# adaLN transformer block with attention, window pooling and a gated convolutional feed-forward

A Trainium2 kernel in Tile, and a series of changes to it. Each change is traced through the code, then its result is given.

The first phase modulates and normalises blocks of 256 tokens, projects them, applies rope and window pooling, and stores transposed queries and keys, the values and the pooled mix to DRAM scratch. The second phase runs 32 attention units (four query chunks, eight heads): `gen_max` finds row maxima, `gen_unit` accumulates numerator and denominator in two PSUM banks, and the output projection is added to `x`. The third phase handles three token parts: `gen_up` forms seven block products per hidden tile, `gen_gate` applies the three-tap convolution and gating, and `down` adds the down products into `ys`. Matrix operands are split into a rounded F32R half and a remainder, and three of the four cross products are kept. Python generators are stepped against each other to set program order; slots per tag and generated semaphores order all engines and DMAs.

## The kernel

This version passes the check below. Parts that the changes do not touch are left out, as marked.

~~~python
from contextlib import ExitStack
import numpy as np
import concourse.bass as bass
import concourse.tile as tile
from concourse import mybir
from concourse.masks import make_identity
from concourse._compat import with_exitstack
F32 = mybir.dt.float32
F32R = mybir.dt.float32r
BF16 = mybir.dt.bfloat16
AF = mybir.ActivationFunctionType
ALU = mybir.AluOpType
AX = mybir.AxisListType
PSUM = bass.MemoryType.PSUM
P = 128
T = 2048
D = 1024
KD = D // P
NH = 8
HD = 64
NKV = 2
NG = 4
D_FF = 2816
NF = D_FF // P
EPS = 1e-6
BT = 256
NB = T // BT
QC = 512
NC = T // QC
NKT = T // P
HT = 1024
SL = 342
def step(gen, n=1):
    for _ in range(n):
        try:
            next(gen)
        except StopIteration:
            return False
    return True
def drain(gen):
    for _ in gen:
        pass
@with_exitstack
def hybrid_block(ctx: ExitStack, tc: tile.TileContext, x, c, w_ada, b_ada, norm1_g, w_in,
# ... lines 45 to 47 left out
    V, S, G, PE, SP = nc.vector, nc.scalar, nc.gpsimd, nc.tensor, nc.sync
# ... lines 49 to 54 left out
    def rows(v):
        return v.rearrange("(a p) -> a p", p=P)
# ... lines 57 to 65 left out
    const = ctx.enter_context(tc.tile_pool(name="const", bufs=1))
    ident = const.tile([P, P], F32, name="ident")
    make_identity(nc, ident)
    identr = const.tile([P, P], F32R, name="identr")
    V.tensor_copy(out=identr, in_=ident)
    ones = const.tile([P, P], F32, name="ones")
    G.memset(ones, 1.0)
    onesz = const.tile([P, 192], F32, name="onesz")
    G.memset(onesz, 0.0)
    G.memset(onesz[:, 64:128], 1.0)
    onesr = const.tile([P, 192], F32R, name="onesr")
    V.tensor_copy(out=onesr, in_=onesz)
    mhalf = const.tile([P, 16], F32, name="mhalf")
    G.memset(mhalf, -0.5)
    cols = const.tile([P, 256], F32, name="cols")
    mod_c = const.tile([P, 4, KD], F32, name="mod_c")
    CC, CB, CN1, CN2, CPS, CCB, CW = 0, 8, 56, 64, 72, 76, 128
    def wcol(tap, j):
        n = tap * 44 + j
        return cols[:, CW + n:CW + n + 1] if n < 128 else cols[:, 120 + n - 128:121 + n - 128]
    def rstd_of(pool, ss, n, inv):
        r = pool.tile([P, n], F32, tag=f"rstd{n}", name="rstd", bufs=2)
        G.tensor_scalar(out=r, in0=ss, scalar1=inv, scalar2=EPS, op0=ALU.mult, op1=ALU.add)
        G.tensor_tensor(out=r, in0=r, in1=mhalf[:, 0:n], op=ALU.pow)
        return r
    with tc.tile_pool(name="p1", bufs=1) as p1, \
            tc.tile_pool(name="ps1", bufs=1, space=PSUM) as ps1:
        wi_hi, wi_lo = ([p1.tile([P, KD, n], F32R, name=f"wi_{nm}{n}") for n in (768, 512)]
                        for nm in ("hi", "lo"))
        def wcols(w, c0, n):
            return w[0][:, :, c0:c0 + n] if c0 < 768 else w[1][:, :, c0 - 768:c0 - 768 + n]
        rows_c = p1.tile([P, 2, BT], F32, tag="hf", name="rows_c", bufs=2)[0:8, 0, 0:P]
        SP.dma_start(out=rows_c, in_=rows(c[0]))
        tpc = ps1.tile([P, 512], F32, tag="tp", name="tpcc", bufs=2)
        PE.transpose(out=tpc[:, 0:8], in_=rows_c, identity=ident[0:8, 0:8])
        cact = const.tile([P, KD], F32, name="cact")
        S.activation(out=cact, in_=tpc[:, 0:8], func=AF.Silu)
        rows_a = p1.tile([P, P], F32, tag="rows", name="rows_a", bufs=2)
# ... lines 104 to 111 left out
        rows_b = p1.tile([P, P], F32, tag="rows", name="rows_b", bufs=2)
        SP.dma_start(out=rows_b, in_=cw[0:128])
        tp = ps1.tile([P, 512], F32, tag="tp", name="tpc", bufs=2)
# ... lines 115 to 117 left out
        g10 = p1.tile([P, 10, HD], F32, name="g10")
        qkrow = p1.tile([P, P], F32, tag="rows", name="qkrow", bufs=2)[0:1, :]
        SP.dma_start(out=qkrow[:, 0:64], in_=q_norm_g.unsqueeze(0))
        SP.dma_start(out=qkrow[:, 64:128], in_=k_norm_g.unsqueeze(0))
        gq = ps1.tile([P, 512], F32, tag="tp", name="gq", bufs=2)
# ... lines 123 to 125 left out
        def big(tag):
            t = p1.tile([P, KD, BT], F32R, tag=tag, name=f"big_{tag}", bufs=2).bitcast(F32)
            t = t.rearrange("p k t -> p (k t)")
            return [t[:, 0:D], t[:, D:2 * D]]
        def small(tag, shape, dtype=F32R, bufs=1):
            t = p1.tile(shape, dtype, tag=tag, name=f"small_{tag}", bufs=bufs)
            if dtype is F32R:
                t = t.bitcast(F32)
            if len(shape) == 3:
                t = t.rearrange("p a b -> p (a b)")
            elif len(shape) == 4:
                t = t.rearrange("p a b c -> p (a b c)")
            return t[:, 0:D]
        BG = V
        def gen_acc(sec, acc, stage, ahead=2, eng=V):
            was = []
            def load(k):
                if k < KD:
                    was.append(stage())
                    SP.dma_start(out=was[k], in_=w_ada[k * P:(k + 1) * P, sec * D:(sec + 1) * D])
# ... lines 146 to 157 left out
        def mod_col(sec, slot, acc):
            ps = ps1.tile([P, 512], F32, tag="pu", name=f"mc{sec}", bufs=2)
            for j in range(KD):
                PE.matmul(ps[:, j:j + 1], acc[:, j * P:(j + 1) * P], ones[:, 0:1], start=True, stop=True)
            tc.keep_in_program_order(
                V.tensor_tensor(out=mod_c[:, slot], in0=ps[:, 0:KD],
                                in1=cols[:, CB + 8 * sec:CB + 8 * sec + 8], op=ALU.add))
        def mod_scale(slot, cn):
            V.scalar_tensor_tensor(out=mod_c[:, slot], in0=mod_c[:, slot], scalar=1.0,
                                   in1=cols[:, cn:cn + 8], op0=ALU.add, op1=ALU.mult)
        def new_acc(sec):
            return p1.tile([P, D], F32, tag="macc", name=f"macc{sec}", bufs=1)
        def stage():
            return p1.tile([P, D], F32, tag="stage", name="stage", bufs=2)
        def gen_col(sec, slot, cn=None):
            acc = new_acc(sec)
            yield from gen_acc(sec, acc, stage, eng=BG)
            for _ in range(4):
                yield
            mod_col(sec, slot, acc)
            if cn is not None:
                mod_scale(slot, cn)
            yield
        def gen_row(sec, slot):
# ... lines 182 to 187 left out
            for n in range(2):
                ps = ps1.tile([P, 512], F32, tag="pu", name=f"mr{sec}_{n}", bufs=2)
# ... lines 190 to 198 left out
            for i, k in enumerate(ks):
# ... lines 200 to 206 left out
                wh = p1.tile([P, D], F32R, tag="woh", name=f"woh{k}", bufs=1)
# ... lines 208 to 213 left out
        def gen_h(b):
            xns = []
            for t in range(2):
                tok = b * BT + t * P
                xt = p1.tile([P, D], F32, tag="xt", name=f"xt{tok}", bufs=3)
                SP.dma_start(out=xt, in_=x[tok:tok + P])
                junk = p1.tile([P, D], BF16, tag="junk", name=f"junk{tok}", bufs=1)
                ss = p1.tile([P, 1], F32, tag="ss", name=f"ss{tok}", bufs=2)
# ... lines 222 to 226 left out
            h_hi = p1.tile([P, KD, BT], F32R, tag="h_hi", name=f"h_hi{b}", bufs=2)
            h_lo = p1.tile([P, KD, BT], F32R, tag="h_lo", name=f"h_lo{b}", bufs=2)
            hts[b] = (h_hi, h_lo)
            for kp in range(KD // 2):
                tp = ps1.tile([P, 2, BT], F32, tag="tp", name=f"tp{b}_{kp}", bufs=2)
                hf = p1.tile([P, 2, BT], F32, tag="hf", name=f"hf{b}_{kp}", bufs=2)
# ... lines 233 to 250 left out
        def stage_a():
            it[0] += 1
            return bufs_a[(it[0] - 1) % len(bufs_a)]
# ... lines 254 to 272 left out
        wp_hi = p1.tile([P, NG, P], F32R, name="wp_hi")
        wp_lo = p1.tile([P, NG, P], F32R, name="wp_lo")
# ... lines 275 to 278 left out
        edge = p1.tile([P, NG, 16], F32, name="edge")
# ... lines 280 to 287 left out
        UW = BT + 24
        RB = 0
        prev_u = [None] * NG
        def gen_u(b, us):
            h_hi, h_lo = hts[b]
            last = b == NB - 1
            for g in range(NG):
                u = p1.tile([P, UW], F32, tag=f"u{g}", name=f"u{b}_{g}", bufs=2 + g // 2)
# ... lines 296 to 301 left out
                ps = ps1.tile([P, 512], F32, tag="pu", name=f"pu{b}_{g}", bufs=2)
# ... lines 303 to 312 left out
        def gen_qkv(b, t, chains):
# ... lines 314 to 316 left out
            pa = ps1.tile([P, 512], F32, tag="pq", name=f"pa{tok}", bufs=3)
            pb = ps1.tile([P, 512], F32, tag="pq", name=f"pb{tok}", bufs=3)
# ... lines 319 to 325 left out
            raw = p1.tile([P, 10, HD], F32, tag="raw", name=f"raw{tok}", bufs=2)
            rf = raw.rearrange("p h d -> p (h d)")
            S.copy(out=rf[:, 0:384], in_=pa[:, 0:384])
            S.copy(out=rf[:, 384:640], in_=pb[:, 0:256])
            vst = p1.tile([P, NKV, P], F32R, tag="vst", name=f"vst{tok}", bufs=2)
            for a in range(NKV):
                pv = pb[:, 256 + 64 * a:320 + 64 * a]
                vh = vst[:, a, 64 - 64 * a:128 - 64 * a]
                S.copy(out=vh, in_=pv)
                V.tensor_tensor(out=vst[:, a, 64 * a:64 * a + 64], in0=pv, in1=vh.bitcast(F32),
                                op=ALU.subtract)
            SP.dma_start(out=v_scr[tok:tok + P], in_=vst.bitcast(F32))
            cs_t = p1.tile([P, 2, HD], F32, tag="rope", name=f"rope{tok}", bufs=2)
            SP.dma_start(out=cs_t, in_=rope[tok:tok + P])
            chains.append((b, tok, raw, cs_t))
        def gen_rope(b, tok, raw, cs_t, res):
            E = V if b >= RB else G
            t1 = p1.tile([P, 10, HD], F32, tag="t1", name=f"t1{tok}", bufs=1)
            S.activation(out=t1, in_=raw, func=AF.Square)
            V.tensor_tensor(out=raw, in0=raw, in1=g10, op=ALU.mult)
            yield
            ss = p1.tile([P, 10], F32, tag="ss10", name=f"ss10{tok}", bufs=2)
            V.tensor_reduce(out=ss, in_=t1, axis=AX.X, op=ALU.add)
            r = rstd_of(p1, ss, 10, 1.0 / HD)
            yield
            yield
            V.tensor_tensor(out=raw, in0=raw, in1=r.unsqueeze(2).broadcast_to([P, 10, HD]), op=ALU.mult)
            yield
            sn = cs_t[:, 1].rearrange("p (x y i) -> p x y i", x=2, y=2)
            for y in range(2):
                for ax in range(2):
                    o_ = t1.rearrange("p h (x y i) -> p h x y i", x=2, y=2)[:, :, ax, y]
                    i_ = raw.rearrange("p h (x y i) -> p h x y i", x=2, y=2)[:, :, ax, 1 - y]
                    E.tensor_tensor(out=o_, in0=i_, in1=sn[:, ax, y].unsqueeze(1).broadcast_to([P, 10, 16]),
                                    op=ALU.mult)
            E.tensor_tensor(out=raw, in0=raw, in1=cs_t[:, 0].unsqueeze(1).broadcast_to([P, 10, HD]),
                            op=ALU.mult)
            yield
            yield
            V.tensor_tensor(out=raw, in0=raw, in1=t1, op=ALU.add)
            khl = p1.tile([P, NKV, 4, HD], F32R, tag="khl", name=f"khl{tok}", bufs=1)
            for i in range(2):
                S.copy(out=khl[:, :, i], in_=raw[:, 8:10])
            V.tensor_tensor(out=khl[:, :, 2], in0=raw[:, 8:10], in1=khl[:, :, 0].bitcast(F32),
                            op=ALU.subtract)
            S.copy(out=khl[:, :, 3], in_=ones.rearrange("p (a d) -> p a d", a=2))
            yield
            qhl = p1.tile([P, NH, 2, HD], F32R, tag="qhl", name=f"qhl{tok}", bufs=1)
            S.copy(out=qhl[:, :, 0], in_=raw[:, 0:8])
            V.tensor_tensor(out=qhl[:, :, 1], in0=raw[:, 0:8], in1=qhl[:, :, 0].bitcast(F32),
                            op=ALU.subtract)
            res.append((tok, qhl, khl))
            yield
        def gen_tr(tok, qhl, khl):
            for _ in range(4):
                yield
            tr = ps1.tile([P, 4, P], F32R, tag="tr", name=f"trk{tok}", bufs=1)
            for a in range(NKV):
                for i in range(2):
                    PE.transpose(out=tr[:, 2 * i + a],
                                 in_=khl[:, a, 2 * i:2 * i + 2].rearrange("p a d -> p (a d)"),
                                 identity=identr)
                    yield
            kst = p1.tile([P, 2 * NKV, P], F32, tag="kst", name=f"kst{tok}", bufs=1)
            S.copy(out=kst, in_=tr.bitcast(F32))
            SP.dma_start(out=k_scr[:, :, :, tok:tok + P].rearrange("i a p t -> p (i a) t"), in_=kst)
            if tok >= T - BT:
                qst = stage().rearrange("p (h t) -> p h t", t=P)
            else:
                qst = p1.tile([P, NH, P], F32, tag="qst", name=f"qst{tok}", bufs=1)
            for hb in range(2):
                tr = ps1.tile([P, 4, P], F32R, tag="tr", name=f"tr{tok}_{hb}", bufs=1)
                for h in range(4):
                    PE.transpose(out=tr[:, h], in_=qhl[:, hb * 4 + h].rearrange("p a d -> p (a d)"),
                                 identity=identr)
                    yield
                S.copy(out=qst[:, hb * 4:hb * 4 + 4], in_=tr.bitcast(F32))
            SP.dma_start(out=q_scr[:, :, tok:tok + P].rearrange("h p t -> p h t"), in_=qst)
        def windows(b, us):
            last = b == NB - 1
            nout = BT + (8 if last else 0)
            L = 16 + BT + (8 if last else 0)
            res = []
            for g in range(NG):
# ... lines 410 to 412 left out
                for lev in range(g + 1):
                    sh = 1 << lev
                    dst = p1.tile([P, UW], F32, tag=f"win{lev % 2}", name=f"win{b}_{g}_{lev}", bufs=1)
# ... lines 416 to 418 left out
                pf = p1.tile([P, 264], F32, tag="pf", name=f"pf{b}_{g}", bufs=1)
# ... lines 420 to 431 left out
                ph = p1.tile([P, 264], F32R, tag="ph", name=f"ph{b}_{g}", bufs=2)
                pl = p1.tile([P, 264], F32R, tag="pl", name=f"pl{b}_{g}", bufs=2)
# ... lines 434 to 438 left out
        def gen_mix(b, us):
            nout = BT + (8 if b == NB - 1 else 0)
            t0 = b * BT
            mst = [p1.tile([P, NG, 264], F32R, tag=f"mst{i}", name=f"mst{b}_{i}", bufs=1) for i in range(2)]
# ... lines 443 to 446 left out
            for g in range(NG):
# ... lines 448 to 452 left out
                ps = ps1.tile([P, 512], F32, tag="pu", name=f"pm{b}_{g}", bufs=2)
# ... lines 454 to 464 left out
        def chain(*gens):
            for g in gens:
                yield from g
# ... lines 468 to 519 left out
    with tc.tile_pool(name="po", bufs=1, side="right", reuse_waits="tile") as po, \
            tc.tile_pool(name="ps2", bufs=1, space=PSUM, reuse_waits="tile") as ps2:
        ctx2 = ExitStack()
        ctx4 = ExitStack()
        pw = ctx4.enter_context(tc.tile_pool(name="pw", bufs=1, side="right", reuse_waits="tile"))
        px = ctx2.enter_context(tc.tile_pool(name="px", bufs=1, side="right", reuse_waits="tile"))
        p2 = ctx2.enter_context(tc.tile_pool(name="p2", bufs=1, reuse_waits="tile"))
        kA = p2.tile([P, NKV, T], F32R, name="kA")
        kB = p2.tile([P, NKV, T], F32R, name="kB")
        vt = p2.tile([P, NKT, 5 * HD], F32R, name="vt")
        p2.tile([P, QC], F32, tag="att", name="att_place", bufs=1)
        wo = [[pool.tile([P, 4, D], F32R, name=f"wo{half}_{i}") for i in range(2)]
              for half, pool in ((0, po), (1, pw))]
        def load_kv(a):
            for t0, t1 in ((0, T - BT), (T - BT, T)):
                for i, m in enumerate((kA, kB)):
                    G.dma_start(out=m[:, a, t0:t1], in_=k_scr[i, a, :, t0:t1])
                G.dma_start(out=vt[:, t0 // P:t1 // P, 192 * a:192 * a + P],
                            in_=v_scr[t0:t1, a].rearrange("(n p) d -> p n d", p=P))
        def load_wo(half):
            for i, m in enumerate(wo[half]):
                G.dma_start(out=m, in_=wo_scr[i, half * 4 * P:(half + 1) * 4 * P].rearrange(
                    "(k p) n -> p k n", p=P))
        V.tensor_copy(out=vt[:, :, 128:192], in_=ones[:, 0:64].unsqueeze(1).broadcast_to([P, NKT, 64]))
        units = [(c_, h) for c_ in range(NC) for h in range(NH)]
        NU = len(units)
        qtiles = {}
        def load_q(u):
            if u >= NU:
                return
            c_, h = units[u]
            qa = p2.tile([P, QC], F32R, tag="qa", name=f"qa{u}", bufs=3)
            qb = p2.tile([P, QC], F32R, tag="qb", name=f"qb{u}", bufs=3)
            cs = slice(c_ * QC, (c_ + 1) * QC)
            G.dma_start(out=qa, in_=q_scr[h, :, cs])
            G.dma_start(out=qb[0:64], in_=q_scr[h, 0:64, cs])
            qtiles[u] = (qa, qb)
        def gen_max(u):
# ... lines 558 to 560 left out
            mx = p2.tile([P, 4, 4], F32, tag="mx", name=f"mx{u}", bufs=2)
            for jq in range(16):
                for j, qt in ((jq // 4, jq % 4) if u == 0 else (jq % 4, jq // 4),):
                    ps = ps2.tile([P, 512], F32, tag="mx", name=f"pmx{u}_{qt}_{j}", bufs=2)
                    PE.matmul(ps, qa[:, qt * P:(qt + 1) * P], kA[:, a, j * 512:(j + 1) * 512],
                              start=True, stop=True)
                    V.tensor_reduce(out=mx[:, qt, j:j + 1], in_=ps, axis=AX.X, op=ALU.max)
                    yield
            nm = p2.tile([P, 4], F32R, tag="nm", name=f"nm{u}", bufs=2)
            V.tensor_reduce(out=nm, in_=mx, axis=AX.X, op=ALU.max, negate=True)
            row = ps2.tile([P, 512], F32, tag="mx", name=f"row{u}", bufs=2)
            yield
            for qt in range(4):
                PE.matmul(row[0:1, qt * P:(qt + 1) * P], nm[:, qt:qt + 1], identr, start=True, stop=True)
            S.copy(out=qb[64:65, :], in_=row[0:1, :])
            yield
        att = {}
        open_units = {}
        ONE_PE = 2
        E1, E2 = V, G
        def gen_unit(u):
            c_, h = units[u]
            a = h // 4
            qa, qb = qtiles.pop(u)
            acc = p2.tile([P, QC], F32, tag="acc", name=f"acc{u}", bufs=1)
            A = ps2.tile([P, 512], F32, tag="A", name=f"A{u}", bufs=1)
            B = ps2.tile([P, 512], F32, tag="B", name=f"B{u}", bufs=1)
            o64 = slice(64 * a, 64 * a + P)
            pend = []
            first = []
            def pv(kt, ph, pl):
                PE.matmul(A, vt[:, kt, 192 * a:192 * a + P], ph, start=kt == 0, stop=kt == NKT - 1)
                PE.matmul(B, vt[:, kt, 64 + 64 * a:192 + 64 * a], pl, start=kt == 0, stop=False)
                if kt >= NKT - ONE_PE:
                    PE.matmul(B, onesr[:, o64], ph, start=False, stop=False)
            for kt in range(NKT):
                ks = slice(kt * P, (kt + 1) * P)
                s = ps2.tile([P, 512], F32, tag="S", name=f"S{u}_{kt}", bufs=3)
                PE.matmul(s, kA[:, a, ks], qa, start=True, stop=False)
                PE.matmul(s, kB[0:65, a, ks], qb[0:65], start=False, stop=True)
                ph = p2.tile([P, QC], F32R, tag="ph", name=f"ph{u}_{kt}", bufs=4)
                pl = p2.tile([P, QC], F32R, tag="pl", name=f"pl{u}_{kt}", bufs=3)
                S.activation(out=ph, in_=s, func=AF.Exp, scale=0.125)
                S.activation(out=s, in_=s, func=AF.Exp, scale=0.125)
                V.tensor_tensor(out=pl, in0=s, in1=ph.bitcast(F32), op=ALU.subtract)
                if kt == 1:
                    G.tensor_tensor(out=acc, in0=first[0].bitcast(F32), in1=ph.bitcast(F32), op=ALU.add)
                elif 1 < kt < NKT - ONE_PE:
                    G.tensor_tensor(out=acc, in0=acc, in1=ph.bitcast(F32), op=ALU.add)
                first.append(ph)
                pend.append((kt, ph, pl))
                if len(pend) > 2:
                    pv(*pend.pop(0))
                yield
            while pend:
                pv(*pend.pop(0))
                yield
            PE.matmul(B, onesz[:, o64], acc, start=False, stop=True)
            dr = slice(64 * a, 64 * a + 64)
            rr = slice(64 - 64 * a, 128 - 64 * a)
            r0 = 64 - 64 * a
            o1 = p2.tile([P, QC], F32, tag="o1", name=f"o1{u}", bufs=1)
            rb = p2.tile([P, QC], F32, tag="rb", name=f"rb{u}", bufs=1)
            rc = p2.tile([P, 4], F32, tag="rc", name=f"rc{u}", bufs=2)
            S.copy(out=o1[dr], in_=A[rr])
            S.copy(out=o1[r0:r0 + 1], in_=B[r0:r0 + 1])
            V.tensor_tensor(out=o1[dr], in0=A[dr], in1=o1[dr], op=ALU.add)
            V.tensor_tensor(out=o1[dr], in0=B[dr], in1=o1[dr], op=ALU.add)
            if u == NU - 1:
                V.reciprocal(out=o1[r0:r0 + 1], in_=o1[r0:r0 + 1])
                open_units[u] = (o1, o1[r0:r0 + 1], dr)
                yield
                return
            SP.dma_start(out=r_scr[u, 0], in_=o1[r0:r0 + 1])
            SP.dma_start(out=rc, in_=r_scr[u, 0].rearrange("o (p i) -> (o p) i", i=4))
            V.reciprocal(out=rc, in_=rc)
            SP.dma_start(out=r_scr[u, 1].rearrange("o (p i) -> (o p) i", i=4), in_=rc)
            SP.dma_start(out=rb[dr], in_=r_scr[u, 1].broadcast_to([64, QC]))
            open_units[u] = (o1, rb, dr)
            yield
        def finish(u):
            c_, h = units[u]
            o1, rb, dr = open_units.pop(u)
            if u == NU - 1:
                row, rb = rb, ps2.tile([P, 512], F32, tag="A", name="rb_last", bufs=1)
                PE.matmul(rb, ones[64 - dr.start:65 - dr.start, :], row, start=True, stop=True)
            if h == 0:
                pool = po if c_ % 2 else px
                att[c_] = pool.tile([P, 4, QC], F32R, tag="atth", name=f"atth{c_}", bufs=1), \
                    pool.tile([P, 4, QC], F32R, tag="attl", name=f"attl{c_}", bufs=1)
            if h % 2 == 0:
                att["f"] = p2.tile([P, QC], F32, tag="att", name=f"att{u}", bufs=1)
# ... lines 653 to 655 left out
            E = V if u == NU - 1 else E1
            E.tensor_tensor(out=at[lo:lo + 64], in0=o1[dr], in1=rb[dr], op=ALU.mult)
            if h % 2 == 1:
                S.copy(out=ah[:, h // 2], in_=at)
                E = V if u == NU - 1 else E2
                E.tensor_tensor(out=al[:, h // 2], in0=at, in1=ah[:, h // 2].bitcast(F32),
                                op=ALU.subtract)
        def load_mix(c_):
            cs = slice(c_ * QC, (c_ + 1) * QC)
            src = []
            for i in range(2):
                m = pw.tile([P, NG, QC], F32R, tag=f"mix{i}", name=f"mix{i}_{c_}", bufs=1)
                G.dma_start(out=m, in_=mix_scr[i, :, :, cs].rearrange("g p t -> p g t"))
                src.append(m)
            return src
        def gen_half(ps, src, half, t, n, start, stop):
            (sh, sl), (wh, wl) = src, wo[half]
            ts_, ns = slice(t * P, (t + 1) * P), slice(n * 512, (n + 1) * 512)
            i = 0
            for k in range(4):
                for l_, r_ in ((sh, wh), (sh, wl), (sl, wh)):
                    PE.matmul(ps, l_[:, k, ts_], r_[:, k, ns], start=start and i == 0, stop=stop and i == 11)
                    i += 1
                    yield
        def gen_out(c_, half, wait=0):
# ... lines 681 to 686 left out
            for t in range(4):
                tok = c_ * QC + t * P
                for n in range(2):
                    ns = slice(n * 512, (n + 1) * 512)
                    x1 = px.tile([P, 512], F32, tag="x1", name=f"x1{tok}_{n}_{half}", bufs=2)
                    SP.dma_start(out=x1, in_=x[tok:tok + P, ns] if half == 1 else x1_scr[tok:tok + P, ns])
                    ps = ps2.tile([P, 512], F32, tag="misc", name=f"po{tok}_{n}_{half}", bufs=1)
# ... lines 694 to 696 left out
        def gen_ln2(t, x1, junk, hts, bank, stat, wait):
            tok = t * P
            ss = stat.tile([P, 1], F32, tag="ss2", name=f"ss2{tok}", bufs=2)
# ... lines 700 to 717 left out
        def ln2_early(t):
            xt = pw.tile([P, NG, QC], F32R, tag="mix0", name=f"lx{t}", bufs=1)
            ht = pw.tile([P, NG, QC], F32R, tag="mix1", name=f"lh{t}", bufs=1)
            xt = xt.bitcast(F32).rearrange("p g t -> p (g t)")
            ht = ht.bitcast(F32).rearrange("p g t -> p (g t)")
            SP.dma_start(out=xt[:, 0:D], in_=x1_scr[t * P:(t + 1) * P])
            yield from gen_ln2(t, xt[:, 0:D], lambda: xt[:, D:2 * D], lambda q: ht[:, q * 512:(q + 1) * 512],
                               lambda nm: ps2.tile([P, 512], F32, tag="misc", name=nm, bufs=1), p2, LW)
        LW = (4, 4)
        tails = []
        def gen_tail_pool(tags, mix):
            for tag, bufs in tags:
                t, n = divmod(len(tails), 2)
                ps = ps2.tile([P, 512], F32, tag=tag, name=f"pt{t}_{n}", bufs=bufs)
                tails.append(ps)
                yield from gen_half(ps, mix, 1, t, n, True, False)
        mix3 = []
        def gen_first():
            mix3.extend(load_mix(NC - 1))
            for _ in range(12):
                yield
            yield from gen_tail_pool((("misc", 1), ("mx", 2), ("mx", 2)), mix3)
# ... lines 740 to 752 left out
        FU = 1
# ... lines 754 to 787 left out
        pa = ctx3.enter_context(tc.tile_pool(name="pa", bufs=1, reuse_waits="tile"))
        PARTS = ((0, 640, 322), (640, 768, 386), (1408, 640, 322))
        OPS = ("b11", "t2", "b21", "t3", "t1", "t4", "b22")
        def raw4(name):
            return pa.tile([P, D], F32, tag="raw4", name=name, bufs=4)
        def raw2(name):
            return pa.tile([P, 512], F32, tag="raw2", name=name, bufs=3)
        def gen_ops(p, res):
# ... lines 796 to 798 left out
            for nm in OPS:
                t[nm] = tuple(pa.tile([P, 4, 386], F32R, tag=f"{nm}{i}", name=f"{nm}{i}_{p}", bufs=1)
                              for i in range(2))
            lo = max(o0 - 1, 0)
            hi = min(o0 - 1 + 2 * N, T)
            c0 = lo - (o0 - 1)
            c1 = hi - (o0 - 1)
            for k in range(4):
                hb = []
                for kh in range(2):
                    kk = 4 * kh + k
                    r = raw4(f"hb{p}_{k}_{kh}")[:, 0:2 * N]
                    SP.dma_start(out=r[:, c0:c1], in_=h2_scr[kk, :, lo:hi])
                    S.activation(out=r[:, c0:c1], in_=r[:, c0:c1], func=AF.Identity,
                                 scale=mod_c[:, 3, kk:kk + 1], bias=mod_c[:, 2, kk:kk + 1])
                    if c0:
                        G.memset(r[:, 0:c0], 0.0)
                    if c1 < 2 * N:
                        G.memset(r[:, c1:2 * N], 0.0)
                    hb.append(r)
                    yield
                b11, b12, b21, b22 = hb[0][:, 0:N], hb[0][:, N:2 * N], hb[1][:, 0:N], hb[1][:, N:2 * N]
                def split(nm, src):
                    h_, l_ = t[nm][0][:, k, 0:N], t[nm][1][:, k, 0:N]
                    if p == 0 and nm in ("t1", "t3"):
                        V.tensor_copy(out=h_, in_=src)
                    else:
                        pin(S.copy(out=h_, in_=src))
                    pin(V.tensor_tensor(out=l_, in0=src, in1=h_.bitcast(F32), op=ALU.subtract))
                t1 = raw2(f"t1_{p}_{k}")[:, 0:N]
# ... lines 829 to 846 left out
        def gen_w(p, j, res):
# ... lines 848 to 857 left out
            E = V if (p, j) == (0, 0) else G
            def split(nm, src):
                h_ = pv.tile([P, 4, P], F32R, tag="whi", name=f"wh_{nm}{p}_{j}", bufs=7)
                l_ = pv.tile([P, 4, P], F32R, tag="wlo", name=f"wl_{nm}{p}_{j}", bufs=7)
                hf, lf = h_.rearrange("p k f -> p (k f)"), l_.rearrange("p k f -> p (k f)")
                S.copy(out=hf, in_=src)
                eng = V if E is V or PARTS[p][1] < 768 and nm in ("s3", "s4") else G
                eng.tensor_tensor(out=lf, in0=src, in1=hf.bitcast(F32), op=ALU.subtract)
                w[nm] = (h_, l_)
# ... lines 867 to 887 left out
        TW = ((1, 4), (1, 2), (1, 2), (1, 2))
        def gen_tail_att():
            src = att.pop(NC - 1)
            for t in range(4):
                tok = (NC - 1) * QC + t * P
                x1 = pv.tile([P, D], F32, tag=f"y{t}", name=f"x1{tok}", bufs=1)
# ... lines 894 to 903 left out
        def bank(nm):
            if ps3:
                return ps3[0].tile([P, 512], F32, tag="py", name=nm, bufs=3)
            return ps2.tile([P, 512], F32, tag="S", name=nm, bufs=3)
# ... lines 908 to 914 left out
        pv = ctx3.enter_context(tc.tile_pool(name="pv", bufs=1, reuse_waits="tile"))
# ... lines 916 to 923 left out
    with tc.tile_pool(name="p3", bufs=1, reuse_waits="tile") as p3, \
            tc.tile_pool(name="ps3", bufs=1, space=PSUM, reuse_waits="tile") as ps3_:
        ps3.append(ps3_)
        def gen_wd(p, j, n, tag=""):
            src = p3.tile([P, 512], F32, tag="wds", name=f"wds{p}_{j}_{n}", bufs=2)
            SP.dma_start(out=src, in_=w_down[j * P:(j + 1) * P, n * 512:(n + 1) * 512])
            yield
            shape = [P, 4, P] if tag else [P, 512]
            pool = pv if tag else p3
            h_ = pool.tile(shape, F32R, tag=tag + "hi" if tag else "wdh", name=f"wdh{p}_{j}_{n}", bufs=7 if tag else 3)
            l_ = pool.tile(shape, F32R, tag=tag + "lo" if tag else "wdl", name=f"wdl{p}_{j}_{n}", bufs=7 if tag else 3)
            if tag:
                h_, l_ = (m.rearrange("p a b -> p (a b)") for m in (h_, l_))
            S.copy(out=h_, in_=src)
            eng = V if PARTS[p][1] < 768 else G
            eng.tensor_tensor(out=l_, in0=src, in1=h_.bitcast(F32), op=ALU.subtract)
            wds[(p, j, n)] = (h_, l_)
            yield
        G1, O0, O1, O2 = 2, 0, 1, 2
        PROD = (("1", "a11", "b11"), ("6", "s2", "t2"), ("2", "a12", "b21"), ("7", "s3", "t3"),
                ("5", "s1", "t1"), ("4", "a22", "t4"), ("3", "s4", "b22"))
        def gen_up(p, j, kmajor, res):
            o0, no, N = PARTS[p]
            w = wres.pop((p, j))
            o = ops[p]
            ug = p3.tile([P, 772], F32, tag="ug", name=f"ug{p}_{j}", bufs=1)
            uv = p3.tile([P, 772], F32, tag="uv", name=f"uv{p}_{j}", bufs=1)
            p1s = p3.tile([P, 386], F32, tag="p1s", name=f"p1s{p}_{j}", bufs=1)[:, 0:N]
            w1 = p3.tile([P, 386], F32, tag="w1", name=f"w1{p}_{j}", bufs=1)[:, 0:N]
            w7 = p3.tile([P, 386], F32, tag="w7", name=f"w7{p}_{j}", bufs=1)[:, 0:N]
            res.append((p, j, ug, uv))
            def bank(i):
                py = kmajor and i < 2
                return ps3_.tile([P, 512], F32, tag="py" if py else "pp", name=f"pp{PROD[i][0]}{p}_{j}",
                                bufs=3 if py else 5)[:, 0:N]
            def prod(ps, i, k):
                (ah, al), (bh, bl) = w[PROD[i][1]], o[PROD[i][2]]
                for m, (l_, r_) in enumerate(((ah, bh), (ah, bl), (al, bh))):
                    mm = PE.matmul(ps, l_[:, k], r_[:, k, 0:N], start=k == 0 and m == 0, stop=k == 3 and m == 2)
                    if kmajor:
                        tc.keep_in_program_order(mm)
                    yield
            def add(i, ps):
                if i == 0:
                    S.copy(out=p1s, in_=ps)
                elif i == 1:
                    V.tensor_tensor(out=w1, in0=ps, in1=p1s, op=ALU.add)
                elif i == 2:
                    V.tensor_tensor(out=ug[:, 0:N], in0=ps, in1=p1s, op=ALU.add)
                elif i == 3:
                    V.tensor_tensor(out=w7, in0=ps, in1=w1, op=ALU.add)
                elif i == 4:
                    V.tensor_tensor(out=uv[:, N:2 * N], in0=ps, in1=w7, op=ALU.add)
                    V.tensor_tensor(out=w1, in0=ps, in1=w1, op=ALU.add)
                elif i == 5:
                    V.tensor_tensor(out=uv[:, 0:N], in0=w7, in1=ps, op=ALU.subtract)
                else:
                    V.tensor_tensor(out=ug[:, N:2 * N], in0=ps, in1=w1, op=ALU.add)
            if kmajor:
                banks = [bank(i) for i in range(7)]
                for k in range(4):
                    for i in range(7):
                        yield from prod(banks[i], i, k)
                for i in range(7):
                    add(i, banks[i])
            else:
                for i in range(7):
                    ps = bank(i)
                    for k in range(4):
                        yield from prod(ps, i, k)
                    add(i, ps)
        def gen_gate(p, j, ug, uv):
            o0, no, N = PARTS[p]
            ac = []
            for gv, u in ((0, ug), (1, uv)):
                fj = gv * NF + j
                t_ = p3.tile([P, 768], F32, tag=f"ac{gv}", name=f"ac{gv}{p}_{j}", bufs=1)[:, 0:no]
                S.activation(out=t_, in_=u[:, 1:1 + no], func=AF.Identity,
                             scale=wcol(1, fj), bias=cols[:, CCB + fj:CCB + fj + 1])
                yield
                V.scalar_tensor_tensor(out=t_, in0=u[:, 0:no], scalar=wcol(0, fj), in1=t_,
                                       op0=ALU.mult, op1=ALU.add)
                yield
                V.scalar_tensor_tensor(out=t_, in0=u[:, 2:2 + no], scalar=wcol(2, fj), in1=t_,
                                       op0=ALU.mult, op1=ALU.add)
                if gv == 0:
                    S.activation(out=t_, in_=t_, func=AF.Silu)
                yield
                ac.append(t_)
            ag, av = ac
            V.tensor_tensor(out=ag, in0=ag, in1=av, op=ALU.mult)
            gh = p3.tile([P, 768], F32R, tag="gh", name=f"gh{p}_{j}", bufs=2)[:, 0:no]
            gl = p3.tile([P, 768], F32R, tag="gl", name=f"gl{p}_{j}", bufs=2)[:, 0:no]
            S.copy(out=gh, in_=ag)
            yield
            V.tensor_tensor(out=gl, in0=ag, in1=gh.bitcast(F32), op=ALU.subtract)
            gres[(p, j)] = (gh, gl)
            yield
        def down(p, js, n, t):
            ns = slice(n * 512, (n + 1) * 512)
            ts_ = slice(t * P, (t + 1) * P)
            ps = ps3_.tile([P, 512], F32, tag="py", name=f"py{p}_{js[0]}_{t}_{n}", bufs=3)
            i = 0
            for j in js:
                (gh, gl), (dh, dl) = gres[(p, j)], wds[(p, j, n)]
                for l_, r_ in ((gh, dh), (gh, dl), (gl, dh)):
                    PE.matmul(ps, l_[:, ts_], r_, start=i == 0, stop=i == 3 * len(js) - 1)
                    i += 1
            if js[0] == 0:
                S.copy(out=ys[t][:, ns], in_=ps)
            else:
                V.tensor_tensor(out=ys[t][:, ns], in0=ps, in1=ys[t][:, ns], op=ALU.add)
        def gen_down(p, js, n):
            for t in range(PARTS[p][1] // P):
                down(p, js, n, t)
                yield
        def gen_finish(p, n):
            ns = slice(n * 512, (n + 1) * 512)
            gb = p3.tile([P, 512], F32, tag="wds", name=f"gb{p}_{n}", bufs=2)
            SP.dma_start(out=gb, in_=g_scr[:, ns])
            for t in range(PARTS[p][1] // P):
                tok = PARTS[p][0] + t * P
                xr = raw2(f"xr{p}_{n}_{t}")
                SP.dma_start(out=xr, in_=x1_scr[tok:tok + P, ns])
                yt = ys[t][:, ns]
                V.tensor_tensor(out=yt, in0=yt, in1=gb, op=ALU.mult)
                V.tensor_tensor(out=yt, in0=yt, in1=xr, op=ALU.add)
                SP.dma_start(out=out[tok:tok + P, ns], in_=yt)
                yield
        def chain2(*gens):
            for g in gens:
                yield from g
        gres, wds = {}, {}
        seq = [(p, j) for p in range(len(PARTS)) for j in range(NF)]
        L = NF - 1
        gate = iter(())
        held = iter(())
        fin = iter(())
        for idx, (p, j) in enumerate(seq):
            nt = PARTS[p][1] // P
            nxt = gen_w(*seq[idx + 1], wres) if idx + 1 < len(seq) else iter(())
            late = (lambda p=p, j=j: chain2(gen_down(p, (j - 2,), 0), gen_down(p, (j - 2,), 1)))
            dn = late() if 2 <= j < L else iter(())
            if j == 2:
                drain(fin)
                while aux:
                    drain(aux.pop(0))
                ys = [(pv if t < 5 else p3).tile([P, D], F32, tag=f"y{t}", name=f"y{p}_{t}", bufs=1)
                      for t in range(nt)]
            wdg = chain2(*(gen_wd(p, j - 1, n) for n in range(1 if j == L else 2))) if j >= 1 else iter(())
            res = []
            n = 0
            done = 0
            for _ in gen_up(p, j, j == 0 and p > 0, res):
# ... lines 1078 to 1080 left out
                if n % 8 == 4:
                    step(gate)
                if n in (8, 20, 50, 60):
                    step(wdg)
                if (n - 4) * 2 * nt >= done * 78:
                    step(dn)
                    done += 1
                if n % 14 == 9:
                    step(fin)
                if aux and n % 4 == 1 and not step(aux[0]):
                    aux.pop(0)
            drain(dn)
            drain(gate)
            drain(nxt)
            drain(wdg)
            drain(held)
            held = iter(())
# ... lines 1098 to 1102 left out
            if p + 1 < len(PARTS):
                opg = gen_ops(p + 1, ops)
                for n in range(2):
                    dn = gen_down(p, (L - 2,), n)
                    while step(dn):
                        step(gate, G1)
                        step(opg, O1 if n else O0)
                    drain(gen_wd(p, L if n == 0 else L - 1, n))
                drain(gate)
                dn = gen_down(p, (L - 1, L), 0)
                while step(dn):
                    step(opg, O2)
                drain(gen_wd(p, L, 1))
                drain(opg)
                held = gen_down(p, (L - 1, L), 1)
                fin = gen_finish(p, 0)
            else:
                wdg = chain2(gen_wd(p, L, 0, "w"), gen_wd(p, L - 1, 1, "w"), gen_wd(p, L, 1, "w"))
                dn = late()
                while step(dn):
                    step(gate)
                    step(wdg)
                drain(gate)
                drain(wdg)
                gb = raw4("gb_last")
                SP.dma_start(out=gb, in_=g_scr)
                for t in range(nt):
                    tok = PARTS[p][0] + t * P
                    xr = raw4(f"xr_last{t}")
                    SP.dma_start(out=xr, in_=x1_scr[tok:tok + P])
                    for n in range(2):
                        ns = slice(n * 512, (n + 1) * 512)
                        down(p, (L - 1, L), n, t)
                        yt = ys[t][:, ns]
                        V.tensor_tensor(out=yt, in0=yt, in1=gb[:, ns], op=ALU.mult)
                        V.tensor_tensor(out=yt, in0=yt, in1=xr[:, ns], op=ALU.add)
                        SP.dma_start(out=out[tok:tok + P, ns], in_=yt)
_INS = ["x", "c", "w_ada", "b_ada", "norm1_g", "w_in", "q_norm_g", "k_norm_g", "w_pool", "pool_scale",
        "w_out", "norm2_g", "w_up", "conv_w", "conv_b", "w_down"]
def _rope_table():
    f32 = np.float32
    row = np.repeat(np.arange(T // 64), 64).astype(f32)
    col = np.tile(np.arange(64), T // 64).astype(f32)
    inv = (f32(1.0) / np.power(f32(10000.0), np.arange(0, 32, 2, dtype=f32) / f32(32))).astype(f32)
    tab = np.zeros((T, 2, HD), f32)
    for ax, pos in enumerate((row, col)):
        ang = (pos[:, None] * inv[None, :]).astype(f32)
        cs, sn = np.cos(ang).astype(f32), np.sin(ang).astype(f32)
        o = 32 * ax
        tab[:, 0, o:o + 16] = cs
        tab[:, 0, o + 16:o + 32] = cs
        tab[:, 1, o:o + 16] = -sn
        tab[:, 1, o + 16:o + 32] = sn
    return tab
def kernel(**inputs):
# ... lines 1158 to 1161 left out
    for name in _INS:
        a = np.ascontiguousarray(inputs[name])
        arrays[f"in_{name}_dram"] = a
        args.append(nc.dram_tensor(f"in_{name}_dram", a.shape, mybir.dt.from_np(a.dtype),
# ... lines 1166 to 1168 left out
    args.append(nc.dram_tensor("in_rope_dram", tab.shape, F32, kind="ExternalInput").ap())
    args.append(nc.dram_tensor("out_0_dram", (1, T, D), F32, kind="ExternalOutput").ap())
# ... lines 1171 to 1175 left out
~~~

## The check

Each version is built for the chip and then run in the instruction-level simulator with its race detector on. The run must end, and the outputs must be finite and agree with the reference within bounds. A version can fail by a data race (a PSUM bank conflict among them), a semaphore race, a deadlock, NaN or inf, wrong values, a read of memory that it has not written, or a refusal by the build. The simulator fills memory that was never written with NaN and refuses most reads of bytes that still belong to an earlier tile. Tile gives a tile its slot at its first write; tiles of one tag take their slots in the order in which the code first writes them, while other ready work may be reordered; a deadlock over slots is found when the kernel is built.

## Change 1, to the kernel above

~~~diff
--- before.py
+++ after.py
@@ -576,8 +576,9 @@
             yield
         att = {}
         open_units = {}
-        ONE_PE = 2
+        ONE_PE = 3
         E1, E2 = V, G
+        EA, XY = V, 0
         def gen_unit(u):
             c_, h = units[u]
             a = h // 4
@@ -612,10 +613,18 @@
                 if len(pend) > 2:
                     pv(*pend.pop(0))
                 yield
+            ah = p2.tile([P, QC], F32R, tag="ph", name=f"ah{u}", bufs=4)
+            al = p2.tile([P, QC], F32R, tag="pl", name=f"al{u}", bufs=3)
             while pend:
+                if len(pend) == 1:
+                    S.copy(out=ah, in_=acc)
+                    EA.tensor_tensor(out=al, in0=acc, in1=ah.bitcast(F32), op=ALU.subtract)
                 pv(*pend.pop(0))
                 yield
-            PE.matmul(B, onesz[:, o64], acc, start=False, stop=True)
+            for _ in range(XY):
+                yield
+            PE.matmul(B, onesr[:, o64], ah, start=False, stop=False)
+            PE.matmul(B, onesr[:, o64], al, start=False, stop=True)
             dr = slice(64 * a, 64 * a + 64)
             rr = slice(64 - 64 * a, 128 - 64 * a)
             r0 = 64 - 64 * a
@@ -809,8 +818,8 @@
                     kk = 4 * kh + k
                     r = raw4(f"hb{p}_{k}_{kh}")[:, 0:2 * N]
                     SP.dma_start(out=r[:, c0:c1], in_=h2_scr[kk, :, lo:hi])
-                    S.activation(out=r[:, c0:c1], in_=r[:, c0:c1], func=AF.Identity,
-                                 scale=mod_c[:, 3, kk:kk + 1], bias=mod_c[:, 2, kk:kk + 1])
+                    pin(S.activation(out=r[:, c0:c1], in_=r[:, c0:c1], func=AF.Identity,
+                                     scale=mod_c[:, 3, kk:kk + 1], bias=mod_c[:, 2, kk:kk + 1]))
                     if c0:
                         G.memset(r[:, 0:c0], 0.0)
                     if c1 < 2 * N:
@@ -939,7 +948,7 @@
             eng.tensor_tensor(out=l_, in0=src, in1=h_.bitcast(F32), op=ALU.subtract)
             wds[(p, j, n)] = (h_, l_)
             yield
-        G1, O0, O1, O2 = 2, 0, 1, 2
+        G1, O0, O1, O2 = 2, 0, 1, 3
         PROD = (("1", "a11", "b11"), ("6", "s2", "t2"), ("2", "a12", "b21"), ("7", "s3", "t3"),
                 ("5", "s1", "t1"), ("4", "a22", "t4"), ("3", "s4", "b22"))
         def gen_up(p, j, kmajor, res):
@@ -1012,8 +1021,12 @@
                 ac.append(t_)
             ag, av = ac
             V.tensor_tensor(out=ag, in0=ag, in1=av, op=ALU.mult)
-            gh = p3.tile([P, 768], F32R, tag="gh", name=f"gh{p}_{j}", bufs=2)[:, 0:no]
-            gl = p3.tile([P, 768], F32R, tag="gl", name=f"gl{p}_{j}", bufs=2)[:, 0:no]
+            if (p, j) == seq[-1]:
+                gh, gl = (pa.tile([P, 4, 386], F32R, tag=f"b11{i}", name=f"g{i}_last", bufs=1)
+                          .rearrange("p a b -> p (a b)")[:, 0:no] for i in range(2))
+            else:
+                gh = p3.tile([P, 768], F32R, tag="gh", name=f"gh{p}_{j}", bufs=2)[:, 0:no]
+                gl = p3.tile([P, 768], F32R, tag="gl", name=f"gl{p}_{j}", bufs=2)[:, 0:no]
             S.copy(out=gh, in_=ag)
             yield
             V.tensor_tensor(out=gl, in0=ag, in1=gh.bitcast(F32), op=ALU.subtract)
@@ -1049,6 +1062,27 @@
                 V.tensor_tensor(out=yt, in0=yt, in1=gb, op=ALU.mult)
                 V.tensor_tensor(out=yt, in0=yt, in1=xr, op=ALU.add)
                 SP.dma_start(out=out[tok:tok + P, ns], in_=yt)
+                yield
+        gb_last = []
+        OPEN, ZV = 6, 2
+        def gen_last(p):
+            gb = p3.tile([P, D], F32, tag="y5", name="gb_last", bufs=1)
+            gb_last.append(gb)
+            SP.dma_start(out=gb, in_=g_scr)
+            todo = []
+            nt = PARTS[p][1] // P
+            for t in range(nt + 1):
+                if t < nt:
+                    tok = PARTS[p][0] + t * P
+                    xr = raw4(f"xr_last{t}")
+                    SP.dma_start(out=xr, in_=x1_scr[tok:tok + P])
+                    G.tensor_tensor(out=ys[t], in0=ys[t], in1=gb, op=ALU.mult)
+                    todo.append((ys[t], xr))
+                if t > 0:
+                    yt, xr = todo.pop(0)
+                    E = V if t <= ZV else G
+                    E.tensor_tensor(out=yt, in0=yt, in1=xr, op=ALU.add)
+                yield
                 yield
         def chain2(*gens):
             for g in gens:
@@ -1071,6 +1105,10 @@
                 ys = [(pv if t < 5 else p3).tile([P, D], F32, tag=f"y{t}", name=f"y{p}_{t}", bufs=1)
                       for t in range(nt)]
             wdg = chain2(*(gen_wd(p, j - 1, n) for n in range(1 if j == L else 2))) if j >= 1 else iter(())
+            end = idx + 1 == len(seq)
+            if end:
+                wdg = chain2(wdg, gen_wd(p, L - 1, 1, "w"), gen_wd(p, L, 0, "w"), gen_wd(p, L, 1, "w"))
+                dn = gen_last(p)
             res = []
             n = 0
             done = 0
@@ -1080,7 +1118,7 @@
                     step(nxt)
                 if n % 8 == 4:
                     step(gate)
-                if n in (8, 20, 50, 60):
+                if n in (8, 20, 50, 60) or end and n % 8 == 0:
                     step(wdg)
                 if (n - 4) * 2 * nt >= done * 78:
                     step(dn)
~~~

The softmax denominator's summed part now goes through the PE as rounded halves `ah` and `al`, the last unit's gated tiles move to the `b11` slots, and `gen_last` gates `ys` and adds the residual during the last `gen_up`. Two things are to be checked: whether `ah` and `al` get `ph` and `pl` slots without a circular wait, and whether `ys` receives gate and residual exactly once.

When the `kt` loop of `gen_unit` ends, `pend` holds entries 14 and 15. `ah` is first written once `len(pend) == 1`, as the seventeenth `ph` tile over four slots, so it needs tile 12 released. Tile 12 is read by its `pl` subtraction, by the `acc` addition (12 is below `NKT - ONE_PE` = 13) and by `pv` of 12, traced in iteration 14. `al` needs `pl` tile 13, last read by `pv` of 13 in iteration 15. None of these readers waits for `ah` or `al`, so no circle forms.

With `L` = 21, `late` runs for `2 <= j < L`, so `ys` holds down products 0 to 18 when `gen_last` turns it into `ys`·gb + x1. The tail is untouched by the diff: `late()` adds product 19, `down(p, (L - 1, L), n, t)` adds 20 and 21, and then come `V.tensor_tensor(out=yt, in0=yt, in1=gb[:, ns], op=ALU.mult)` and the addition of `xr[:, ns]`.

With S for products 0–18 and R for 19–21, `out` receives gb·(gb·S + x1 + R) + x1 where gb·(S + R) + x1 is due. Rows 1408 to 2047 are wrong.

Verdict: it gives wrong values.

Result: the version gave wrong values.

~~~text
output 0 (1, 2048, 1024): relative error 5.318e-01 (under 2e-2 is asked for); farthest at (0, 1438, 326): -115.57646942138672 for 122.77703094482422
~~~

## Change 2, to the kernel above

~~~diff
--- before.py
+++ after.py
@@ -339,7 +339,7 @@
             SP.dma_start(out=cs_t, in_=rope[tok:tok + P])
             chains.append((b, tok, raw, cs_t))
         def gen_rope(b, tok, raw, cs_t, res):
-            E = V if b >= RB else G
+            E = V if b == NB - 1 else G
             t1 = p1.tile([P, 10, HD], F32, tag="t1", name=f"t1{tok}", bufs=1)
             S.activation(out=t1, in_=raw, func=AF.Square)
             V.tensor_tensor(out=raw, in0=raw, in1=g10, op=ALU.mult)
@@ -389,10 +389,7 @@
             kst = p1.tile([P, 2 * NKV, P], F32, tag="kst", name=f"kst{tok}", bufs=1)
             S.copy(out=kst, in_=tr.bitcast(F32))
             SP.dma_start(out=k_scr[:, :, :, tok:tok + P].rearrange("i a p t -> p (i a) t"), in_=kst)
-            if tok >= T - BT:
-                qst = stage().rearrange("p (h t) -> p h t", t=P)
-            else:
-                qst = p1.tile([P, NH, P], F32, tag="qst", name=f"qst{tok}", bufs=1)
+            qst = p1.tile([P, NH, P], F32, tag="qst", name=f"qst{tok}", bufs=1)
             for hb in range(2):
                 tr = ps1.tile([P, 4, P], F32R, tag="tr", name=f"tr{tok}_{hb}", bufs=1)
                 for h in range(4):
@@ -534,8 +531,7 @@
             for t0, t1 in ((0, T - BT), (T - BT, T)):
                 for i, m in enumerate((kA, kB)):
                     G.dma_start(out=m[:, a, t0:t1], in_=k_scr[i, a, :, t0:t1])
-                G.dma_start(out=vt[:, t0 // P:t1 // P, 192 * a:192 * a + P],
-                            in_=v_scr[t0:t1, a].rearrange("(n p) d -> p n d", p=P))
+            G.dma_start(out=vt[:, :, 192 * a:192 * a + P], in_=v_scr[:, a].rearrange("(n p) d -> p n d", p=P))
         def load_wo(half):
             for i, m in enumerate(wo[half]):
                 G.dma_start(out=m, in_=wo_scr[i, half * 4 * P:(half + 1) * 4 * P].rearrange(
@@ -559,8 +555,8 @@
             a = h // 4
             qa, qb = qtiles[u]
             mx = p2.tile([P, 4, 4], F32, tag="mx", name=f"mx{u}", bufs=2)
-            for jq in range(16):
-                for j, qt in ((jq // 4, jq % 4) if u == 0 else (jq % 4, jq // 4),):
+            for qt in range(4):
+                for j in range(4):
                     ps = ps2.tile([P, 512], F32, tag="mx", name=f"pmx{u}_{qt}_{j}", bufs=2)
                     PE.matmul(ps, qa[:, qt * P:(qt + 1) * P], kA[:, a, j * 512:(j + 1) * 512],
                               start=True, stop=True)
~~~

Most rope products move to the GPSIMD engine, every token tile uses `qst`, `vt` is loaded by one DMA per head group, and `gen_max` always runs query-tile first. Two things are to be checked: whether each `qst` store to `q_scr` completes before the single slot is rewritten, and whether the whole-range `vt` load waits for every `v_scr` store it reads.

`gen_tr` fills `qst` with two `S.copy` calls of four heads each, and one `SP.dma_start` into `q_scr` reads all eight. The tag has `bufs=1`, so the next token tile's first copy gets the slot only after the earlier tile is released, and the release depends on every accessor, the store included. The Trainium skill's page "DMA: Bandwidth & Descriptors" says that only the full count of 16 means a transfer is complete. The store needs nothing from the next tile, so the 16 token tiles use the slot in turn.

Sixteen stores `SP.dma_start(out=v_scr[tok:tok + P], in_=vst.bitcast(F32))` write 128 rows each, 2048 in all, and the `p1` block closes before `load_kv` is traced. The load of `v_scr[:, a]` overlaps all sixteen and waits for each. It writes `vt` columns 0:128 or 192:320, clear of the ones in 128:192.

In `gen_rope`, the products moved to GPSIMD touch only the SBUF tiles `raw`, `t1` and `cs_t`, and `V.tensor_tensor(out=raw, in0=raw, in1=t1, op=ALU.add)` waits for their writes. `gen_max` still visits all sixteen pairs.

Verdict: it passes the check.

Result: the version passed the check.

## Change 3, to the kernel above

~~~diff
--- before.py
+++ after.py
@@ -809,8 +809,8 @@
                     kk = 4 * kh + k
                     r = raw4(f"hb{p}_{k}_{kh}")[:, 0:2 * N]
                     SP.dma_start(out=r[:, c0:c1], in_=h2_scr[kk, :, lo:hi])
-                    S.activation(out=r[:, c0:c1], in_=r[:, c0:c1], func=AF.Identity,
-                                 scale=mod_c[:, 3, kk:kk + 1], bias=mod_c[:, 2, kk:kk + 1])
+                    pin(S.activation(out=r[:, c0:c1], in_=r[:, c0:c1], func=AF.Identity,
+                                     scale=mod_c[:, 3, kk:kk + 1], bias=mod_c[:, 2, kk:kk + 1]))
                     if c0:
                         G.memset(r[:, 0:c0], 0.0)
                     if c1 < 2 * N:
@@ -939,7 +939,7 @@
             eng.tensor_tensor(out=l_, in0=src, in1=h_.bitcast(F32), op=ALU.subtract)
             wds[(p, j, n)] = (h_, l_)
             yield
-        G1, O0, O1, O2 = 2, 0, 1, 2
+        G1, O0, O1, O2 = 3, 0, 1, 3
         PROD = (("1", "a11", "b11"), ("6", "s2", "t2"), ("2", "a12", "b21"), ("7", "s3", "t3"),
                 ("5", "s1", "t1"), ("4", "a22", "t4"), ("3", "s4", "b22"))
         def gen_up(p, j, kmajor, res):
@@ -1012,8 +1012,12 @@
                 ac.append(t_)
             ag, av = ac
             V.tensor_tensor(out=ag, in0=ag, in1=av, op=ALU.mult)
-            gh = p3.tile([P, 768], F32R, tag="gh", name=f"gh{p}_{j}", bufs=2)[:, 0:no]
-            gl = p3.tile([P, 768], F32R, tag="gl", name=f"gl{p}_{j}", bufs=2)[:, 0:no]
+            if (p, j) == seq[-1]:
+                gh, gl = (pa.tile([P, 4, 386], F32R, tag=f"b11{i}", name=f"g{i}_last", bufs=1)
+                          .rearrange("p a b -> p (a b)")[:, 0:no] for i in range(2))
+            else:
+                gh = p3.tile([P, 768], F32R, tag="gh", name=f"gh{p}_{j}", bufs=2)[:, 0:no]
+                gl = p3.tile([P, 768], F32R, tag="gl", name=f"gl{p}_{j}", bufs=2)[:, 0:no]
             S.copy(out=gh, in_=ag)
             yield
             V.tensor_tensor(out=gl, in0=ag, in1=gh.bitcast(F32), op=ALU.subtract)
@@ -1049,6 +1053,27 @@
                 V.tensor_tensor(out=yt, in0=yt, in1=gb, op=ALU.mult)
                 V.tensor_tensor(out=yt, in0=yt, in1=xr, op=ALU.add)
                 SP.dma_start(out=out[tok:tok + P, ns], in_=yt)
+                yield
+        gb_last = []
+        OPEN, ZV = 6, 2
+        def gen_last(p):
+            gb = p3.tile([P, D], F32, tag="y5", name="gb_last", bufs=1)
+            gb_last.append(gb)
+            SP.dma_start(out=gb, in_=g_scr)
+            todo = []
+            nt = PARTS[p][1] // P
+            for t in range(nt + 1):
+                if t < nt:
+                    tok = PARTS[p][0] + t * P
+                    xr = raw4(f"xr_last{t}")
+                    SP.dma_start(out=xr, in_=x1_scr[tok:tok + P])
+                    G.tensor_tensor(out=ys[t], in0=ys[t], in1=gb, op=ALU.mult)
+                    todo.append((ys[t], xr))
+                if t > 0:
+                    yt, xr = todo.pop(0)
+                    E = V if t <= ZV else G
+                    E.tensor_tensor(out=yt, in0=yt, in1=xr, op=ALU.add)
+                yield
                 yield
         def chain2(*gens):
             for g in gens:
@@ -1071,6 +1096,10 @@
                 ys = [(pv if t < 5 else p3).tile([P, D], F32, tag=f"y{t}", name=f"y{p}_{t}", bufs=1)
                       for t in range(nt)]
             wdg = chain2(*(gen_wd(p, j - 1, n) for n in range(1 if j == L else 2))) if j >= 1 else iter(())
+            end = idx + 1 == len(seq)
+            if end:
+                wdg = chain2(wdg, gen_wd(p, L - 1, 1, "w"), gen_wd(p, L, 0, "w"), gen_wd(p, L, 1, "w"))
+                dn = gen_last(p)
             res = []
             n = 0
             done = 0
@@ -1080,7 +1109,7 @@
                     step(nxt)
                 if n % 8 == 4:
                     step(gate)
-                if n in (8, 20, 50, 60):
+                if n in (8, 20, 50, 60) or end and n % 8 == 0:
                     step(wdg)
                 if (n - 4) * 2 * nt >= done * 78:
                     step(dn)
~~~

The change pins the `gen_ops` activation, alters the pacing constants, moves the last unit's gated tiles to the `b11` slots, and runs `gen_last` on `ys` during the last `gen_up`. Two things are to be checked: whether each row of `ys` is scaled by `g_scr` and given `x1_scr` exactly once before `out`, and whether the pinned order lets every `raw4` slot be released.

The last part is `(1408, 640, 322)`, so `nt` is 5, and `L` is 21. `late` has run for `2 <= j < L`, leaving down products 0 to 18 in `ys`. During the last `gen_up`, `gen_last` executes `G.tensor_tensor(out=ys[t], in0=ys[t], in1=gb, op=ALU.mult)` and then adds `xr`, read from `x1_scr`, for each of the five tiles.

The tail in the `else` branch is not in the diff. Its `dn = late()` adds product 19 and `down(p, (L - 1, L), n, t)` adds 20 and 21, after which the same `yt` is multiplied by `gb[:, ns]` and given `xr[:, ns]` again. Products 0–18 are therefore gated twice, and x1 enters once multiplied by gb and once plain. All 640 rows from 1408 on leave with wrong values.

The pinned `S.activation` in `gen_ops` works in place on `r` and needs that tile's own load and two `mod_c` columns. In `gen_last`, `todo` holds at most two `xr` tiles against four `raw4` slots. Neither stops the program, so the wrong rows are what is stored.

Verdict: it gives wrong values.

Result: the version gave wrong values.

~~~text
output 0 (1, 2048, 1024): relative error 5.318e-01 (under 2e-2 is asked for); farthest at (0, 1438, 326): -115.57649230957031 for 122.77703094482422
~~~

## Change 4, to the kernel above

~~~diff
--- before.py
+++ after.py
@@ -1050,6 +1050,25 @@
                 V.tensor_tensor(out=yt, in0=yt, in1=xr, op=ALU.add)
                 SP.dma_start(out=out[tok:tok + P, ns], in_=yt)
                 yield
+        gb_last = []
+        def gen_last(p):
+            gb = raw4("gb_last")
+            gb_last.append(gb)
+            SP.dma_start(out=gb, in_=g_scr)
+            todo = []
+            nt = PARTS[p][1] // P
+            for t in range(nt + 1):
+                if t < nt:
+                    tok = PARTS[p][0] + t * P
+                    xr = raw4(f"xr_last{t}")
+                    SP.dma_start(out=xr, in_=x1_scr[tok:tok + P])
+                    G.tensor_tensor(out=ys[t], in0=ys[t], in1=gb, op=ALU.mult)
+                    todo.append((ys[t], xr))
+                if t > 0:
+                    yt, xr = todo.pop(0)
+                    V.tensor_tensor(out=yt, in0=yt, in1=xr, op=ALU.add)
+                yield
+                yield
         def chain2(*gens):
             for g in gens:
                 yield from g
@@ -1071,6 +1090,10 @@
                 ys = [(pv if t < 5 else p3).tile([P, D], F32, tag=f"y{t}", name=f"y{p}_{t}", bufs=1)
                       for t in range(nt)]
             wdg = chain2(*(gen_wd(p, j - 1, n) for n in range(1 if j == L else 2))) if j >= 1 else iter(())
+            end = idx + 1 == len(seq)
+            if end:
+                wdg = chain2(wdg, gen_wd(p, L - 1, 1, "w"), gen_wd(p, L, 0, "w"), gen_wd(p, L, 1, "w"))
+                dn = gen_last(p)
             res = []
             n = 0
             done = 0
@@ -1080,7 +1103,7 @@
                     step(nxt)
                 if n % 8 == 4:
                     step(gate)
-                if n in (8, 20, 50, 60):
+                if n in (8, 20, 50, 60) or end and n % 8 == 0:
                     step(wdg)
                 if (n - 4) * 2 * nt >= done * 78:
                     step(dn)
@@ -1117,26 +1140,34 @@
                 held = gen_down(p, (L - 1, L), 1)
                 fin = gen_finish(p, 0)
             else:
-                wdg = chain2(gen_wd(p, L, 0, "w"), gen_wd(p, L - 1, 1, "w"), gen_wd(p, L, 1, "w"))
-                dn = late()
-                while step(dn):
-                    step(gate)
-                    step(wdg)
                 drain(gate)
-                drain(wdg)
-                gb = raw4("gb_last")
-                SP.dma_start(out=gb, in_=g_scr)
-                for t in range(nt):
+                halves = [(t, n) for t in range(nt) for n in range(2)]
+                ps_of = {}
+                def part(i, js):
+                    t, n = halves[i]
+                    if i not in ps_of:
+                        tag, bufs = ("pp", 5) if i in (3, 4, 5, 6, 7) else ("py", 3)
+                        ps_of[i] = ps3_.tile([P, 512], F32, tag=tag, name=f"pl{t}_{n}", bufs=bufs)
+                    ps = ps_of[i]
+                    for j_ in js:
+                        (gh, gl), (dh, dl) = gres[(p, j_)], wds[(p, j_, n)]
+                        for m, (l_, r_) in enumerate(((gh, dh), (gh, dl), (gl, dh))):
+                            PE.matmul(ps, l_[:, t * P:(t + 1) * P], r_, start=j_ == L - 2 and m == 0,
+                                      stop=j_ == L and m == 2)
+                    if js[-1] < L:
+                        return
+                    ns = slice(n * 512, (n + 1) * 512)
                     tok = PARTS[p][0] + t * P
-                    xr = raw4(f"xr_last{t}")
-                    SP.dma_start(out=xr, in_=x1_scr[tok:tok + P])
-                    for n in range(2):
-                        ns = slice(n * 512, (n + 1) * 512)
-                        down(p, (L - 1, L), n, t)
-                        yt = ys[t][:, ns]
-                        V.tensor_tensor(out=yt, in0=yt, in1=gb[:, ns], op=ALU.mult)
-                        V.tensor_tensor(out=yt, in0=yt, in1=xr[:, ns], op=ALU.add)
-                        SP.dma_start(out=out[tok:tok + P, ns], in_=yt)
+                    yt = ys[t][:, ns]
+                    yg = p3.tile([P, 512], F32, tag="wds", name=f"yg{t}_{n}", bufs=2)
+                    V.tensor_tensor(out=yg, in0=ps, in1=gb_last[0][:, ns], op=ALU.mult)
+                    V.tensor_tensor(out=yt, in0=yg, in1=yt, op=ALU.add)
+                    SP.dma_start(out=out[tok:tok + P, ns], in_=yt)
+                for i in range(5):
+                    part(i, (L - 2, L - 1))
+                for i in range(5):
+                    part(i, (L,))
+                    part(5 + i, (L - 2, L - 1, L))
 _INS = ["x", "c", "w_ada", "b_ada", "norm1_g", "w_in", "q_norm_g", "k_norm_g", "w_pool", "pool_scale",
         "w_out", "norm2_g", "w_up", "conv_w", "conv_b", "w_down"]
 def _rope_table():
~~~

`gen_last` now gates `ys` and adds the residual during the last `gen_up`, and `part` accumulates the last three down products in ten PSUM halves. Two things are to be checked: whether the `gh` and `gl` slots of `L - 2` can be released before those of `L` are first written, and whether gate and residual reach each output half exactly once.

The tag `gh` has `bufs=2`, and `L` is 21, so before the last gate writes its tile the slots hold the tiles of 19 and 20. `part(i, (L - 2, L - 1))` reads both for halves 0–4, and `part(5 + i, (L - 2, L - 1, L))` reads both for halves 5–9. Neither slot can be released before halves 8 and 9 have been multiplied.

Halves 3 to 7 take the five `pp` slots; 0, 1, 2, 8 and 9 share `py` with `bufs=3`. Halves 0, 1 and 2 fill it, and each keeps its slot until `part(i, (L,))` has added product 21 and `yg` has read the bank. Product 21 reads the `gh` tile of 21.

The circle closes: that tile waits for a `gh` slot, both slots wait for half 8, half 8 waits for a `py` slot, and all three `py` slots wait for the tile of 21. Tag `gl` has the same two-slot bound. The arithmetic holds: `gen_last` gives gb·S + x1, and `yg` adds gb times the last three products, once per half. The build stops on the slots before any value exists.

Verdict: it deadlocks.

Result: the version deadlocked.

~~~text
DeadlockException: Deadlock detected!
Tile gh2_21_28818 (needed by I-28820, InstTensorCopy from kernel.py::1017) is waiting for a slot of tag 'gh' of pool 'p3' (bufs=2); all of that tag's slots are held by gh2_19_28570, gh2_20_28761.
Tile pl4_0_28927 (needed by I-28928, InstMatmult from kernel.py::1155) is waiting for a slot of tag 'py' of pool 'ps3' (bufs=3); all of that tag's slots are held by pl0_0_28822, pl0_1_28829, pl1_0_28836.
If the tiles on a line above must be live at the same time, raise bufs= for their tag or give some of them another tag.
  line 1202, in kernel: with tile.TileContext(nc) as tc:
~~~

## Change 5, to the kernel above

~~~diff
--- before.py
+++ after.py
@@ -1012,8 +1012,12 @@
                 ac.append(t_)
             ag, av = ac
             V.tensor_tensor(out=ag, in0=ag, in1=av, op=ALU.mult)
-            gh = p3.tile([P, 768], F32R, tag="gh", name=f"gh{p}_{j}", bufs=2)[:, 0:no]
-            gl = p3.tile([P, 768], F32R, tag="gl", name=f"gl{p}_{j}", bufs=2)[:, 0:no]
+            if (p, j) == seq[-1]:
+                gh, gl = (pa.tile([P, 4, 386], F32R, tag=f"b11{i}", name=f"g{i}_last", bufs=1)
+                          .rearrange("p a b -> p (a b)")[:, 0:no] for i in range(2))
+            else:
+                gh = p3.tile([P, 768], F32R, tag="gh", name=f"gh{p}_{j}", bufs=2)[:, 0:no]
+                gl = p3.tile([P, 768], F32R, tag="gl", name=f"gl{p}_{j}", bufs=2)[:, 0:no]
             S.copy(out=gh, in_=ag)
             yield
             V.tensor_tensor(out=gl, in0=ag, in1=gh.bitcast(F32), op=ALU.subtract)
@@ -1049,6 +1053,25 @@
                 V.tensor_tensor(out=yt, in0=yt, in1=gb, op=ALU.mult)
                 V.tensor_tensor(out=yt, in0=yt, in1=xr, op=ALU.add)
                 SP.dma_start(out=out[tok:tok + P, ns], in_=yt)
+                yield
+        gb_last = []
+        def gen_last(p):
+            gb = p3.tile([P, D], F32, tag="y5", name="gb_last", bufs=1)
+            gb_last.append(gb)
+            SP.dma_start(out=gb, in_=g_scr)
+            todo = []
+            nt = PARTS[p][1] // P
+            for t in range(nt + 1):
+                if t < nt:
+                    tok = PARTS[p][0] + t * P
+                    xr = raw4(f"xr_last{t}")
+                    SP.dma_start(out=xr, in_=x1_scr[tok:tok + P])
+                    G.tensor_tensor(out=ys[t], in0=ys[t], in1=gb, op=ALU.mult)
+                    todo.append((ys[t], xr))
+                if t > 0:
+                    yt, xr = todo.pop(0)
+                    V.tensor_tensor(out=yt, in0=yt, in1=xr, op=ALU.add)
+                yield
                 yield
         def chain2(*gens):
             for g in gens:
@@ -1071,6 +1094,10 @@
                 ys = [(pv if t < 5 else p3).tile([P, D], F32, tag=f"y{t}", name=f"y{p}_{t}", bufs=1)
                       for t in range(nt)]
             wdg = chain2(*(gen_wd(p, j - 1, n) for n in range(1 if j == L else 2))) if j >= 1 else iter(())
+            end = idx + 1 == len(seq)
+            if end:
+                wdg = chain2(wdg, gen_wd(p, L - 1, 1, "w"), gen_wd(p, L, 0, "w"), gen_wd(p, L, 1, "w"))
+                dn = gen_last(p)
             res = []
             n = 0
             done = 0
@@ -1080,7 +1107,7 @@
                     step(nxt)
                 if n % 8 == 4:
                     step(gate)
-                if n in (8, 20, 50, 60):
+                if n in (8, 20, 50, 60) or end and n % 8 == 0:
                     step(wdg)
                 if (n - 4) * 2 * nt >= done * 78:
                     step(dn)
~~~

The last unit's gated tiles move to the `b11` slots of `pa`, and `gen_last` scales `ys` and adds the residual during the last `gen_up`, with the extra down weights loaded there too. Two things are to be checked: whether the last `gen_up` finishes reading `b11` before `g0_last` and `g1_last` are written, and whether `ys` is gated and given `x1_scr` exactly once before `out`.

`gh` and `gl` of the last unit are new tiles of the tags `b110` and `b111` in `pa`, each with `bufs=1`. Their slots were held by the part's `b11` operands, read by product "1", the first of the seven in `gen_up`. The first write of each new tile waits for the release of the old one, hence for those matmuls in all 22 units. No matmul of `gen_up` reads the new tiles, and 4 × 386 = 1544 elements hold the 640 needed.

At the last unit `ys` contains down products 0 to 18, since `late` takes `j - 2` for `2 <= j < L` with `L` = 21. `gen_last` multiplies each of the five tiles by `gb` and adds its `x1_scr` rows. The unchanged tail then adds product 19 through `late()`, adds 20 and 21 through `down(p, (L - 1, L), n, t)`, and runs `V.tensor_tensor(out=yt, in0=yt, in1=gb[:, ns], op=ALU.mult)` and the `xr[:, ns]` addition on the same rows.

The first nineteen products carry gb squared, and the residual arrives as gb·x1 + x1. Rows 1408 to 2047 of `out` are wrong.

Verdict: it gives wrong values.

Result: the version gave wrong values.

~~~text
output 0 (1, 2048, 1024): relative error 5.318e-01 (under 2e-2 is asked for); farthest at (0, 1438, 326): -115.57649230957031 for 122.77696228027344
~~~
